# A change to a kernel

A Trainium2 kernel in Tile for eight cores. Each change is traced through the code before it is run; then its result is given, and at the end why.

## The inputs

From the reference program:

~~~python
D_MODEL = 1024
BATCH = 1
SEQ = 256
DEPTH = 1
DEC_BATCH = 1
DEC_SEQ = 1024
PAST_LEN = 128
N_META = 16
GRID_W = 64
HEAD_DIM = 64
ATTN_WIDTH = D_MODEL // 2
N_Q_HEADS = ATTN_WIDTH // HEAD_DIM
N_KV_HEADS = N_Q_HEADS // 4
Q_PER_KV = N_Q_HEADS // N_KV_HEADS
KV_WIDTH = N_KV_HEADS * HEAD_DIM
FOURIER_WIDTH = D_MODEL // 2
N_FOURIER_GROUPS = 4
FOURIER_GROUP = FOURIER_WIDTH // N_FOURIER_GROUPS
D_FF = -(-(8 * D_MODEL) // (3 * 256)) * 256
IN_WIDTH = ATTN_WIDTH + 2 * KV_WIDTH + FOURIER_WIDTH + 2 * D_MODEL
ROPE_AXIS_DIM = HEAD_DIM // 2
ROPE_THETA = 10000.0
Q_BLOCK = 128
EPS = 1e-6
kernel_name = "hybrid_fnet_gqa_axial_rope_encoder"
_drawn_inputs = setup_float32
def setup_float32(seed: int = 0) -> dict:
    key = jax.random.key(0)
    ks = jax.random.split(key, 14)
    def w(k, shape, fan_in, extra=1.0):
        return jax.random.normal(k, shape, jnp.float32) * (fan_in ** -0.5) * extra
    def gain(k, shape):
        return 1.0 + 0.02 * jax.random.normal(k, shape, jnp.float32)
    return {
        "x_prompt": jax.random.normal(ks[0], (BATCH, SEQ, D_MODEL), jnp.float32),
        "x_sample": jax.random.normal(ks[1], (DEC_BATCH, DEC_SEQ, D_MODEL), jnp.float32),
        "meta_tokens": jax.random.normal(ks[2], (N_META, D_MODEL), jnp.float32),
        "norm_mix_g": gain(ks[3], (DEPTH, D_MODEL)),
        "w_in": w(ks[4], (DEPTH, D_MODEL, IN_WIDTH), D_MODEL),
        "q_norm_g": gain(ks[5], (DEPTH, HEAD_DIM)),
        "k_norm_g": gain(ks[6], (DEPTH, HEAD_DIM)),
        "w_attn_o": w(ks[7], (DEPTH, ATTN_WIDTH, D_MODEL), ATTN_WIDTH),
        "w_four_o": w(ks[8], (DEPTH, FOURIER_WIDTH, D_MODEL), FOURIER_WIDTH),
        "w_out": w(ks[9], (DEPTH, D_MODEL, D_MODEL), D_MODEL),
        "norm_ffn_g": gain(ks[10], (DEPTH, D_MODEL)),
        "w_ffn_in": w(ks[11], (DEPTH, D_MODEL, 2 * D_FF), D_MODEL),
        "w_ffn_out": w(ks[12], (DEPTH, D_FF, D_MODEL), D_FF),
        "final_norm_g": gain(ks[13], (D_MODEL,)),
    }
def setup_float32(seed=0):
    import zlib
    import numpy as np
    out = dict(_drawn_inputs(seed))
    spreads = {}
    factors = {'norm_mix_g': 6.827,
     'q_norm_g': 8.0,
     'k_norm_g': 8.0,
     'norm_ffn_g': 4.168,
     'final_norm_g': 2.739}
    for name, (base, spread) in spreads.items():
        noise = np.random.default_rng([zlib.crc32(name.encode()), seed]).standard_normal(out[name].shape)
        drawn = base * np.exp(spread * noise) if base else spread * noise
        out[name] = __import__('jax').numpy.asarray(drawn.astype(out[name].dtype))
    for name, factor in factors.items():
        out[name] = (out[name] * factor).astype(out[name].dtype)
    return out
def setup_inputs():
    return {k: jnp.asarray(v).astype(jnp.bfloat16) for k, v in setup_float32(0).items()}
~~~

## The kernel

This version passes the check below. Parts that the changes do not touch are left out, as marked.

~~~python
import numpy as np
import ml_dtypes
from concourse import mybir
import concourse.bass as bass
from concourse.libnrt import PhysicalAddress, get_dma_mask_from_physical, logical_to_physical_core_id
A8 = ("core_a", "core_b", "hbm")
BF = mybir.dt.bfloat16
F16 = mybir.dt.float16
F32 = mybir.dt.float32
ACT = mybir.ActivationFunctionType
ALU = mybir.AluOpType
AX = mybir.AxisListType
NT = 160
NX = 176
GROUPS = [list(range(8))]
# ... lines 16 to 19 left out
    ident = np.eye(128)
    ones = np.ones((128, 128))
# ... lines 22 to 24 left out
    perm = np.zeros((128, 128))
    perm[d, np.where(d % 32 < 16, d + 16, d - 16)] = 1.0
    a2 = 2 * np.pi * (np.outer(d, d) % 128) / 128
    swap = np.zeros((128, 128))
# ... lines 29 to 32 left out
    css = np.zeros((8, 128, 8, 256))
    csm = np.zeros((8, 16, 320))
    csp = np.zeros((8, 128, 2, 64))
    for r in range(8):
        ts = 128 * r + np.arange(128)
# ... lines 38 to 48 left out
        cs = np.concatenate([np.cos(an), np.sin(an)], 1) / np.sqrt(1040)
        css[r] = cs[16:].reshape(8, 128, 256).transpose(1, 0, 2)
# ... lines 51 to 54 left out
        cs = np.concatenate([np.cos(an), np.sin(an)], 1) / np.sqrt(272)
        csp[r] = cs[16:].reshape(2, 128, 64).transpose(1, 0, 2)
# ... lines 57 to 62 left out
    return dict(pid=pa.pnc, routing_id=pa.rid, dma_engine_mask=get_dma_mask_from_physical(arm.pa.phys, phys))
def chunks(n, c):
    return [(i, min(c, n - i)) for i in range(0, n, c)]
def kernel(tc, ins, outs):
# ... lines 67 to 71 left out
    css_d = nc.inline_tensor(css_n, name="c_css")
    csm_d = nc.inline_tensor(csm_n, name="c_csm")
    csp_d = nc.inline_tensor(csp_n, name="c_csp")
    pid = nc.sync.partition_id()
    ET = mybir.EngineType
    PE, V, A, G, SP = nc.tensor, nc.vector, nc.scalar, nc.gpsimd, nc.sync
    NA = 96
    NB = 64
    from contextlib import ExitStack
    with ExitStack() as es:
        cp = es.enter_context(tc.tile_pool(name="cp", bufs=1))
        wk = es.enter_context(tc.tile_pool(name="wk", bufs=2))
        pp = es.enter_context(tc.tile_pool(name="pp", bufs=1, space=bass.MemoryType.PSUM))
        wp = es.enter_context(tc.tile_pool(name="wp", bufs=1))
        es.enter_context(tc.manual_schedule(engines={ET.PE, ET.DVE, ET.Activation, ET.Pool, ET.SP}))
        def pA(shape, dt=F32, name="pa", tag="A"):
            return pp.tile(shape, dt, name=name, tag=tag, bufs=2)
        xs = cp.tile([128, 1024], BF, name="xs", tag="xs")
        xp = cp.tile([48, 1024], BF, name="xp", tag="xp")
        cb = cp.tile([128, 3, 128], BF, name="cb")
        cf = cp.tile([128, 5, 128], F16, name="cf")
        gal = cp.tile([32, 128], BF, name="gal")
        V.memset(gal[:], 0.0)
        SP.dma_start(out=xs[:], in_=ins["x_sample"][0])
# ... lines 96 to 108 stand in the diff
        blk = cb[:, 2, :]
        perm = cf[:, 0, :]
        identh = cf[:, 3, :]
        swap = cf[:, 4, :]
        w_in = ins["w_in"][0].rearrange("(k p) f -> p k f", p=128)
        w_kv = wp.tile([128, 8, 256], BF, name="w_kv")
        SP.dma_start(out=w_kv[:], in_=w_in[:, :, 512:768])
        w_q = wp.tile([128, 8, 512], BF, name="w_q", tag="ring", bufs=7)
        SP.dma_start(out=w_q[:], in_=w_in[:, :, 0:512])
        rope = cp.tile([128, 2, NX], F16, name="rope")
        SP.dma_start(out=rope[:], in_=rope_d[bass.ds(pid, 1)].squeeze(0))
        w_f = wp.tile([128, 8, 512], BF, name="w_f", tag="late2")
# ... lines 121 to 128 stand in the diff
        fs = cp.tile([128, 512], BF, name="fs")
        fp = cp.tile([32, 512], BF, name="fp")
        vfm = cp.tile([16, 640], BF, name="vfm")
        kA = cp.tile([128, 8, 2, NT], F16, name="kA", tag="kA")
        vA = cp.tile([128, 8, 128], BF, name="vA")
        vP = cp.tile([32, 8, 128], BF, name="vP")
        fA = cp.tile([128, 8, 512], BF, name="fA", tag="fA")
        fP = cp.tile([32, 8, 512], BF, name="fP", tag="fP")
        vQ = cp.tile([128, 2, 128], BF, name="vQ")
        fQ = cp.tile([128, 2, 512], BF, name="fQ")
        sqd = wk.tile([128, 1024], BF, name="sqd", tag="P")
        sqe = wk.tile([48, 1024], BF, name="sqe", tag="P")
        ssx = cp.tile([128, 2], F32, name="ssx")
# ... lines 142 to 178 stand in the diff
                s.src, s.nb, s.w, s.gi, s.out, s.tg = src, nb, width, gi, out, tg
                t = lambda dt, n: wk.tile([128, nb, width], dt, name=n + "%d" % nb, bufs=1)
                s.sq, s.ln, s.rs = t(BF, "sqk"), t(F32, "lnk"), t(F32, "rsk")
                s.qn, s.t1, s.t2 = t(F16, "qn"), t(F32, "t1"), t(F32, "t2")
            def a_sq(s):
                A.activation(s.sq[:], s.src, ACT.Square)
            def p_sum(s):
                s.ps = pA([128, s.nb, s.w], F32, "psn", s.tg)
                PE.matmul(s.ps[:], lhsT=blk, rhs=s.sq[:], start=True, stop=True)
            def a_rs(s):
                A.activation(s.ln[:], s.ps[:], ACT.Ln, bias=eps[:], scale=1.0 / 64)
                A.activation(s.rs[:], s.ln[:], ACT.Exp, scale=-0.5)
            def v_qn(s):
                V.tensor_tensor(out=s.qn[:], in0=s.src, in1=s.rs[:], op=ALU.mult)
            def p_perm(s):
                s.pr = pA([128, s.nb, s.w], F32, "psr", s.tg)
                PE.matmul(s.pr[:], lhsT=perm, rhs=s.qn[:], start=True, stop=True)
            def v_out(s):
                for b in range(s.nb):
                    V.scalar_tensor_tensor(out=s.t1[:, b, :], in0=s.qn[:, b, :], scalar=g[:, 24 + s.gi:25 + s.gi], in1=rope[:, 0, 0:s.w], op0=ALU.mult, op1=ALU.mult)
                for b in range(s.nb):
                    V.scalar_tensor_tensor(out=s.t2[:, b, :], in0=s.pr[:, b, :], scalar=gpm[:, s.gi:s.gi + 1], in1=rope[:, 1, 0:s.w], op0=ALU.mult, op1=ALU.mult)
# ... lines 201 to 301 stand in the diff
            for m in range(mn):
                mm = m0 + m
                for k in range(8):
                    PE.matmul(pg[:, m, :], lhsT=w_g[mm // 4][:, k, (mm % 4) * 128:(mm % 4) * 128 + 128], rhs=hT[:, k, 0:NT], start=(k == 0), stop=(k == 7))
            return lambda: A.activation(tg[:, m0:m0 + mn, :], pg[:, 0:mn, :], ACT.Tanh, scale=0.5)
# ... lines 307 to 319 stand in the diff
            S[h] = pA([128, 1024], F32, "S", "S")
            for c in range(2):
                PE.matmul(S[h][:, c * 512:c * 512 + 512], lhsT=qT[64 * lo:64 * lo + 64, j, 0:128], rhs=kA[64 * lo:64 * lo + 64, c * 4:c * 4 + 4, kv ^ lo, 0:128], start=True, stop=True)
        def v_max(h):
            st[h] = wk.tile([128, 8], F32, name="st", bufs=4)
            V.reduce_max(st[h][:, 0:1], S[h][:], axis=AX.X)
            V.tensor_scalar(out=st[h][:, 1:2], in0=st[h][:, 0:1], scalar1=mm_[:, h % 2, h // 2:h // 2 + 1], scalar2=-0.125, op0=ALU.max, op1=ALU.mult)
        def a_exp(h):
            kv, b = h // 4, h % 4
            if b == 0:
                PT[kv] = wk.tile([128, 8, 4, 128], BF, name="PT", bufs=1)
                PM[kv] = wk.tile([128, 4, 16], BF, name="PM")
            P[h] = wk.tile([128, 1024], BF, name="P")
            A.activation(P[h][:], S[h][:], ACT.Exp, bias=st[h][:, 1:2], scale=0.125, accum_out=st[h][:, 2:3])
            A.activation(PM[kv][:, b, :], smS[:, h % 2, h // 2, :], ACT.Exp, bias=st[h][:, 1:2], scale=0.125, accum_out=st[h][:, 3:4])
        def v_norm(h):
            kv, b = h // 4, h % 4
            V.tensor_tensor(out=st[h][:, 4:5], in0=st[h][:, 2:3], in1=st[h][:, 3:4], op=ALU.add)
            V.reciprocal(out=st[h][:, 5:6], in_=st[h][:, 4:5])
            V.tensor_scalar(out=P[h][:], in0=P[h][:], scalar1=st[h][:, 5:6], scalar2=None, op0=ALU.mult)
            V.tensor_scalar(out=PM[kv][:, b, :], in0=PM[kv][:, b, :], scalar1=st[h][:, 5:6], scalar2=None, op0=ALU.mult)
        def pe_t(h):
            TT[h] = pA([128, 8, 128], BF, "TT", "T")
            for c in range(8):
                PE.transpose(TT[h][:, c, :], P[h][:, c * 128:c * 128 + 128], ident)
        def ev_t(h, act):
            kv, b = h // 4, h % 4
            if act:
# ... lines 348 to 392 stand in the diff
            for c in range(2):
                PE.matmul(pf[:, 256:320], lhsT=fQ[:, c, fc], rhs=csp[:, c, :], start=(c == 0), stop=False)
            PE.matmul(pf[:, 256:320], lhsT=vfm[:, 128 + 128 * j:256 + 128 * j], rhs=csm[:, 256:320], start=False, stop=True)
            ab = wk.tile([128, 320], BF, name="ab")
            V.tensor_copy(out=ab[:], in_=pf[:])
            return ab
        def fourier_b(j, ab):
            py = pA([128, NT], F32, "py", "T")
            PE.matmul(py[:, 0:128], lhsT=cf[:, 1, :], rhs=ab[:, 0:128], start=True, stop=False)
            PE.matmul(py[:, 0:128], lhsT=cf[:, 2, :], rhs=ab[:, 128:256], start=False, stop=True)
            PE.matmul(py[:, 128:160], lhsT=cf[:, 1, :], rhs=ab[:, 256:288], start=True, stop=False)
            PE.matmul(py[:, 128:160], lhsT=cf[:, 2, :], rhs=ab[:, 288:320], start=False, stop=True)
            V.tensor_copy(out=yT[:, j, :], in_=py[:])
        class Prompt:
            def __init__(s, kv):
# ... lines 408 to 414 stand in the diff
                s.st = wk.tile([128, 8], F32, name="st", bufs=4)
                V.reduce_max(s.st[:, 0:1], s.S[:], axis=AX.X)
                V.tensor_scalar(out=s.st[:, 1:2], in0=s.st[:, 0:1], scalar1=-0.125, scalar2=None, op0=ALU.mult)
                s.P = wk.tile([128, 272], BF, name="Pp")
                A.activation(s.P[:], s.S[:], ACT.Exp, bias=s.st[:, 1:2], scale=0.125, accum_out=s.st[:, 2:3])
# ... lines 420 to 426 stand in the diff
                s.PT = wk.tile([128, 3, 128], BF, name="PTp")
                A.copy(out=s.PT[:, 0:2], in_=T[:, 0:2])
# ... lines 429 to 453 stand in the diff
            pa = pA([128, 3, NT], F32, "pao", "A")
            pb_ = pA([128, 3, NT], F32, "pfo2", "S")
            for m in range(mn):
                cs = slice((m0 + m) * 128, (m0 + m) * 128 + 128)
                for k in range(4):
# ... lines 459 to 461 left out
            for m in range(mn):
                cs = slice((m0 + m) * 128, (m0 + m) * 128 + 128)
# ... lines 464 to 472 left out
        CH = chunks(11, 2)
        wfi = []
        for j, (m0, mn) in enumerate(CH):
# ... lines 476 to 480 left out
        wf2 = []
        for j in range(4):
            t = wp.tile([128, 11, 256], BF, name="wf2", tag="ring", bufs=7)
            SP.dma_start(out=t[:], in_=w_f2[:, :, 256 * j:256 * j + 256])
            wf2.append(t)
        x2 = cp.tile([128, 8, NT], F32, name="x2")
        xg2 = cp.tile([128, 8, NT], BF, name="xg2", tag="css")
        sq2 = cp.tile([128, 8, NT], BF, name="sq2", tag="xn")
        px = [pA([128, 3, NT], F32, "px", t) for t in "TSS"]
        CX = chunks(8, 3)
        for k0, kn in ((0, 8),):
            for i, (m0, mn) in enumerate(CX):
# ... lines 493 to 513 stand in the diff
                p = peer(arm, (arm.logical % 8) ^ 1)
                n = bin(p["dma_engine_mask"]).count("1")
                cc.remote_dma(dst, src, remote_sem=sem, **p)
            cc.wait_inc(sem, n, acquire=[dst])
        def ffn_in(own, j):
            m0, mn = CH[j]
# ... lines 520 to 526 left out
            def evac():
                sg = wk.tile([128, 2, NT], BF, name="sg")
                rb = rr2[:, 1 - own, :].unsqueeze(1).to_broadcast([128, mn, NT])
                gn = wk.tile([128, 2, NT], F32, name="gn")
                un = wk.tile([128, 2, NT], BF, name="un")
                V.tensor_tensor(out=gn[:, 0:mn], in0=pg[:, 0:mn], in1=rb, op=ALU.mult)
                A.activation(sg[:, 0:mn], gn[:, 0:mn], ACT.Silu)
# ... lines 534 to 597 stand in the diff
                    cc.remote_dma(dst[:, r, :], src, remote_sem=sem, **peer(arm, 0))
                    if r == 0:
                        n = 0
                        for q in range(8):
                            lg = arm.logical - arm.logical % 8 + q
# ... lines 603 to 616 stand in the diff
~~~

## The check

Each version is built for the chip and then run in the instruction-level simulator with its race detector on. The run must end, and the outputs must be finite and agree with the reference within bounds. A version can fail by a data race, a semaphore race, a deadlock, NaN or inf, wrong values, a read of memory that it has not written, or a refusal by the build. The simulator fills memory that was never written with NaN and refuses most reads of bytes that still belong to an earlier tile. Tile gives a tile its slot at its first write; tiles of one tag take their slots in the order in which the code first writes them, while other ready work may be reordered; a deadlock over slots is found when the kernel is built.

## Change 1, to the kernel above

~~~diff
--- before.py
+++ after.py
@@ -96,13 +96,13 @@
         A.dma_start(out=xp[0:32], in_=ins["x_prompt"][0])
         A.dma_start(out=xp[32:48], in_=ins["meta_tokens"][:, :])
         SP.dma_start(out=cb[:], in_=cb_d[:, :].rearrange("p (a b) -> p a b", a=3))
+        for i, nm in enumerate(("q_norm_g", "k_norm_g")):
+            for h in range(2):
+                SP.dma_start(out=gal[24 + i:25 + i, 64 * h:64 * h + 64], in_=ins[nm][:, :])
         SP.dma_start(out=cf[:], in_=cf_d[:, :].rearrange("p (a b) -> p a b", a=5))
         for i, nm in enumerate(("norm_mix_g", "norm_ffn_g", "final_norm_g")):
             a = ins[nm][0] if nm != "final_norm_g" else ins[nm]
-            (A if i == 0 else G).dma_start(out=gal[8 * i:8 * i + 8], in_=a.rearrange("(k p) -> k p", p=128))
-        for i, nm in enumerate(("q_norm_g", "k_norm_g")):
-            for h in range(2):
-                G.dma_start(out=gal[24 + i:25 + i, 64 * h:64 * h + 64], in_=ins[nm][:, :])
+            A.dma_start(out=gal[8 * i:8 * i + 8], in_=a.rearrange("(k p) -> k p", p=128))
         A.preload_act_table_set("natural_log_exp_and_others")
         ident = cb[:, 0, :]
         ones = cb[:, 1, :]
@@ -121,8 +121,11 @@
         SP.dma_start(out=w_f[:], in_=w_in[:, :, 768:1280])
         eps = cp.tile([128, 1], F32, name="eps")
         V.memset(eps[:], 1e-6)
-        mh = cp.tile([128, NT], F32, name="mh")
+        mh = cp.tile([128, 2], F32, name="mh")
         V.memset(mh[:], -0.5)
+        onef = cp.tile([128, 128], F32, name="onef")
+        G.memset(onef[:], 1.0)
+        idf = cp.tile([128, 128], F32, name="idf")
         kk = cp.tile([128, 2, NX], F16, name="kk")
         vs = cp.tile([128, 128], BF, name="vs")
         vp = cp.tile([32, 128], BF, name="vp")
@@ -142,37 +145,40 @@
         rx = cp.tile([128, 2], F32, name="rx")
         xn = cp.tile([128, 1024], F16, name="xn", tag="xn")
         xpn = cp.tile([48, 1024], F16, name="xpn", tag="xpn")
+        V.memset(ssx[:], 1.0)
         A.activation(sqd[:], xs[:], ACT.Square, accum_out=ssx[:, 0:1])
         V.scalar_tensor_tensor(out=sqe[:], in0=xp[:], scalar=1.0, in1=xp[:], op0=ALU.mult, op1=ALU.mult, accum_out=ssx[0:48, 1:2])
-        V.tensor_scalar(out=rx[0:48, 1:2], in0=ssx[0:48, 1:2], scalar1=1024e-6, scalar2=None, op0=ALU.add)
-        G.tensor_tensor(out=rx[0:48, 1:2], in0=rx[0:48, 1:2], in1=mh[0:48, 0:1], op=ALU.pow)
-        V.tensor_scalar(out=rx[:, 0:1], in0=ssx[:, 0:1], scalar1=1024e-6, scalar2=None, op0=ALU.add)
-        G.tensor_tensor(out=rx[:, 0:1], in0=rx[:, 0:1], in1=mh[:, 0:1], op=ALU.pow)
+        V.tensor_scalar(out=rx[:], in0=ssx[:], scalar1=1.0 / 1024, scalar2=1e-6, op0=ALU.mult, op1=ALU.add)
+        G.tensor_tensor(out=rx[:], in0=rx[:], in1=mh[:], op=ALU.pow)
         xT = cp.tile([128, 8, NX], BF, name="xT", tag="xT")
-        ptx = pA([128, 8, 256], BF, "ptx", "S")
-        for k in range(8):
-            PE.transpose(ptx[:, k, 0:128], xs[:, k * 128:(k + 1) * 128], ident)
-            PE.transpose(ptx[:, k, 128:176], xp[:, k * 128:(k + 1) * 128], ident[0:48, 0:48])
-        V.tensor_scalar(out=xn[:], in0=xs[:], scalar1=rx[:, 0:1], scalar2=32.0, op0=ALU.mult, op1=ALU.mult)
-        V.tensor_scalar(out=xpn[:], in0=xp[:], scalar1=rx[0:48, 1:2], scalar2=32.0, op0=ALU.mult, op1=ALU.mult)
-        ptg = pA([128, 32], BF, "ptg", "T")
-        PE.transpose(ptg[:], gal[:], ident[0:32, 0:32])
+        for hf in range(2):
+            ptx = pA([128, 4, 256], BF, "ptx", "S")
+            for k in range(4):
+                kx = 4 * hf + k
+                PE.transpose(ptx[:, k, 0:128], xs[:, kx * 128:(kx + 1) * 128], ident)
+                PE.transpose(ptx[:, k, 128:176], xp[:, kx * 128:(kx + 1) * 128], ident[0:48, 0:48])
+            A.copy(out=xT[:, 4 * hf:4 * hf + 4], in_=ptx[:, :, 0:NX])
         g = cp.tile([128, 32], F32, name="g")
         gb = cp.tile([128, 2], F16, name="gb")
+        ptg = pA([128, 32], BF, "ptg", "S")
+        PE.transpose(ptg[:], gal[:], ident[0:32, 0:32])
+        V.tensor_scalar(out=xn[:, 0:512], in0=xs[:, 0:512], scalar1=rx[:, 0:1], scalar2=None, op0=ALU.mult)
+        V.tensor_scalar(out=xpn[:, 0:512], in0=xp[:, 0:512], scalar1=rx[0:48, 1:2], scalar2=None, op0=ALU.mult)
         V.tensor_copy(out=g[:], in_=ptg[:])
-        pth = pA([128, 8, 256], F16, "pth", "S")
-        for k in range(8):
-            PE.transpose(pth[:, k, 0:128], xn[:, k * 128:(k + 1) * 128], identh)
-            PE.transpose(pth[:, k, 128:176], xpn[:, k * 128:(k + 1) * 128], identh[0:48, 0:48])
+        V.tensor_scalar(out=xn[:, 512:1024], in0=xs[:, 512:1024], scalar1=rx[:, 0:1], scalar2=None, op0=ALU.mult)
+        V.tensor_scalar(out=xpn[:, 512:1024], in0=xp[:, 512:1024], scalar1=rx[0:48, 1:2], scalar2=None, op0=ALU.mult)
         hT = cp.tile([128, 8, NX], F16, name="hT")
-        for k in range(8):
-            if k % 2:
-                A.activation(hT[:, k, :], pth[:, k, 0:NX], ACT.Copy, scale=g[:, k:k + 1])
-            else:
-                V.tensor_scalar(out=hT[:, k, :], in0=pth[:, k, 0:NX], scalar1=g[:, k:k + 1], scalar2=None, op0=ALU.mult)
+        for q in range(4):
+            pth = pA([128, 2, 256], F16, "pth", "AT"[q % 2])
+            for k in range(2):
+                kx = 2 * q + k
+                PE.transpose(pth[:, k, 0:128], xn[:, kx * 128:(kx + 1) * 128], identh)
+                PE.transpose(pth[:, k, 128:176], xpn[:, kx * 128:(kx + 1) * 128], identh[0:48, 0:48])
+            A.activation(hT[:, 2 * q, :], pth[:, 0, 0:NX], ACT.Copy, scale=g[:, 2 * q:2 * q + 1])
+            V.tensor_scalar(out=hT[:, 2 * q + 1, :], in0=pth[:, 1, 0:NX], scalar1=g[:, 2 * q + 1:2 * q + 2], scalar2=None, op0=ALU.mult)
         gpm = cp.tile([128, 2], F32, name="gpm")
         V.tensor_copy(out=gb[:], in_=ptg[:, 24:26])
-        pgp = pA([128, 2], F32, "pgp", "T")
+        pgp = pA([128, 2], F32, "pgp", "S")
         qT = cp.tile([128, 4, NT], F16, name="qT")
         class Rope:
             def __init__(s, src, nb, width, gi, out, tg):
@@ -201,101 +207,7 @@
                 V.tensor_tensor(out=s.out, in0=s.t1[:], in1=s.t2[:], op=ALU.add)
         cc_cm = tc.collective(replica_groups=GROUPS, shared_outs=[kA[:], vA[:], vP[:], fA[:], fP[:]], sems=5)
         cc = cc_cm.__enter__()
-        pk = pA([128, 1, NX], F32, "pk", "A")
-        for k in range(8):
-            PE.matmul(pk[:, 0, :], lhsT=w_kv[:, k, 0:128], rhs=hT[:, k, :], start=(k == 0), stop=(k == 7))
-        PE.matmul(pgp[:], lhsT=perm, rhs=gb[:], start=True, stop=True)
-        V.tensor_copy(out=gpm[:], in_=pgp[:])
-        def q_block(p, b2, b):
-            for k in range(8):
-                PE.matmul(p[:, b2, :], lhsT=w_q[:, k, 128 * b:128 * b + 128], rhs=hT[:, k, 0:NT], start=(k == 0), stop=(k == 7))
-        rk = Rope(pk[:], 1, NX, 1, kk[:, 0:1, :], "T")
-        rk.a_sq()
-        pv = []
-        for i, (t0, tn) in enumerate(((0, 128), (128, 48))):
-            p = pA([128, 128], F32, "pv", "S")
-            pv.append(p)
-            for k in range(8):
-                PE.matmul(p[0:tn], lhsT=hT[:, k, t0:t0 + tn], rhs=w_kv[:, k, 128:256], start=(k == 0), stop=(k == 7))
-            if i == 0:
-                rk.p_sum()
-        rk.a_rs()
-        rk.v_qn()
-        rk.p_perm()
-        A.copy(out=vs[:], in_=pv[0][:])
-        A.copy(out=vp[:], in_=pv[1][0:32])
-        A.copy(out=vfm[:, 0:128], in_=pv[1][32:48])
-        pq0 = pA([128, 2, NT], F32, "pq", "A")
-        q_block(pq0, 0, 0)
-        rk.v_out()
-        psw = pA([128, NX], F32, "psw", "T")
-        PE.matmul(psw[:], lhsT=swap, rhs=kk[:, 0, :], start=True, stop=True)
-        V.tensor_copy(out=kk[:, 1, :], in_=psw[:])
-        RP = "R p f -> S p R f"
-        i0 = cc.remote_dma_broadcast_einops(kA[:], kk[:, :, 0:NT], remote_sem=cc.sems[0], repeat="R p a f -> S p R a f")
-        i1 = cc.remote_dma_broadcast_einops(vA[:], vs[:], remote_sem=cc.sems[1], repeat=RP)
-        i2 = cc.remote_dma_broadcast_einops(vP[:], vp[:], remote_sem=cc.sems[2], repeat=RP)
-        css = cp.tile([128, 8, 256], F16, name="css", tag="css")
-        G.memset(css[0:1, 0, 0:2], 0.0)
-        SP.dma_start(out=css[:], in_=css_d[bass.ds(pid, 1)].squeeze(0))
-        csm = cp.tile([16, 320], F16, name="csm")
-        SP.dma_start(out=csm[:], in_=csm_d[bass.ds(pid, 1)].squeeze(0))
-        csp = cp.tile([128, 2, 64], F16, name="csp")
-        SP.dma_start(out=csp[:], in_=csp_d[bass.ds(pid, 1)].squeeze(0))
         w_g = [wp.tile([128, 8, 512], BF, name="w_g%d" % i, tag="ring", bufs=7) for i in range(4)]
-        for i in range(4):
-            SP.dma_start(out=w_g[i][:], in_=w_in[:, :, 1280 + 512 * i:1792 + 512 * i])
-        q_block(pq0, 1, 1)
-        r0 = Rope(pq0[:], 2, NT, 0, qT[:, 0:2, :], "T")
-        r0.a_sq()
-        pq1 = pA([128, 2, NT], F32, "pq", "A")
-        q_block(pq1, 0, 2)
-        r0.p_sum()
-        r0.a_rs()
-        q_block(pq1, 1, 3)
-        r0.v_qn()
-        r0.p_perm()
-        pf0 = pA([128, 512], F32, "pf", "S")
-        for k in range(8):
-            PE.matmul(pf0[:], lhsT=hT[:, k, 0:128], rhs=w_f[:, k, :], start=(k == 0), stop=(k == 7))
-        r0.v_out()
-        r1 = Rope(pq1[:], 2, NT, 0, qT[:, 2:4, :], "T")
-        r1.a_sq()
-        r1.p_sum()
-        r1.a_rs()
-        pf1 = pA([128, 512], F32, "pf", "S")
-        for k in range(8):
-            PE.matmul(pf1[0:48], lhsT=hT[:, k, 128:176], rhs=w_f[:, k, :], start=(k == 0), stop=(k == 7))
-            if k == 3:
-                r1.v_qn()
-                r1.p_perm()
-        A.copy(out=fs[:], in_=pf0[:])
-        r1.v_out()
-        A.copy(out=fp[:], in_=pf1[0:32])
-        A.copy(out=vfm[:, 128:640], in_=pf1[32:48])
-        i3 = cc.remote_dma_broadcast_einops(fA[:], fs[:], remote_sem=cc.sems[3], repeat=RP)
-        i4 = cc.remote_dma_broadcast_einops(fP[:], fp[:], remote_sem=cc.sems[4], repeat=RP)
-        w_aof = wp.tile([128, 2, 4, 1024], BF, name="w_aof", tag="late1")
-        w_ao = w_aof[:, 0]
-        w_fo = w_aof[:, 1]
-        G.memset(w_aof[0:1, :, 0, 0:2], 0.0)
-        for s_, n_, d_ in zip(cc.sems, (i0, i1, i2, i3, i4), (kA, vA, vP, fA, fP)):
-            cc.wait_inc(s_, n_, acquire=[d_[:]])
-        cc_cm.__exit__(None, None, None)
-        A.copy(out=xT[:], in_=ptx[:, :, 0:NX])
-        qP = cp.tile([128, 4, 32], F16, name="qP")
-        for kv in range(2):
-            for lo in range(2):
-                A.dma_start(out=qP[64 * kv:64 * kv + 64].rearrange("p (bb l) q -> p bb l q", l=2)[:, :, lo, :], in_=qT[64 * lo:64 * lo + 64, 2 * kv:2 * kv + 2, 128:160])
-        for a in range(4):
-            SP.dma_start(out=vQ[32 * a:32 * a + 32, :, :], in_=vP[:].rearrange("p (b a) f -> p b a f", a=4)[:, :, a, :])
-        for h in range(2):
-            SP.dma_start(out=w_aof[64 * h:64 * h + 64, 0], in_=ins["w_attn_o"][0, 256 * h:256 * h + 256, :].rearrange("(b d) f -> d b f", d=64))
-        SP.dma_start(out=w_aof[:, 1], in_=ins["w_four_o"][0].rearrange("(k p) f -> p k f", p=128))
-        for a in range(4):
-            SP.dma_start(out=fQ[32 * a:32 * a + 32, :, :], in_=fP[:].rearrange("p (b a) f -> p b a f", a=4)[:, :, a, :])
-        w_o = wp.tile([128, 8, 1024], BF, name="w_o", tag="late2")
-        SP.dma_start(out=w_o[:], in_=ins["w_out"][0].rearrange("(k p) f -> p k f", p=128))
         tg = cp.tile([128, 16, NT], BF, name="tg")
         def gates(m0, mn):
             pg = pA([128, 3, NT], F32, "pg", "A")
@@ -307,13 +219,6 @@
         oT = cp.tile([128, 4, NT], BF, name="oT")
         mm_ = cp.tile([128, 2, 4], F32, name="mm_")
         smS = cp.tile([128, 2, 4, 16], F32, name="smS")
-        for lo in range(2):
-            sm = pA([128, 4, 16], F32, "sm", "A")
-            for j in range(4):
-                kv = j // 2
-                PE.matmul(sm[:, j, :], lhsT=qT[64 * lo:64 * lo + 64, j, 0:128], rhs=kk[64 * lo:64 * lo + 64, kv ^ lo, 160:176], start=True, stop=True)
-            V.reduce_max(mm_[:, lo, :], sm[:], axis=AX.X)
-            V.tensor_copy(out=smS[:, lo], in_=sm[:])
         S, P, PM, PT, st, TT = {}, {}, {}, {}, {}, {}
         def pe_s(h):
             lo, kv, j = h % 2, h // 4, h // 2
@@ -348,45 +253,130 @@
                 A.copy(out=PT[kv][:, 3:8, b, :], in_=TT[h][:, 3:8, :])
             else:
                 V.tensor_copy(out=PT[kv][:, 0:3, b, :], in_=TT[h][:, 0:3, :])
+        PTm = {}
+        def pv_m(kv):
+            pm = pA([16, 4, 128], BF, "pm", "T")
+            for b in range(4):
+                PE.transpose(pm[:, b, :], PM[kv][:, b, :], ident)
+            PTm[kv] = wk.tile([16, 4, 128], BF, name="PTm")
+            A.copy(out=PTm[kv][:], in_=pm[:])
         def pv_out(kv):
             lo = 64 * kv
-            pm = pA([16, 4, 128], BF, "pm", "A")
-            for b in range(4):
-                PE.transpose(pm[:, b, :], PM[kv][:, b, :], ident)
-            PTm = wk.tile([16, 4, 128], BF, name="PTm")
-            A.copy(out=PTm[:], in_=pm[:])
-            po = pA([128, 4, 128], F32, "po", "A")
+            po = pA([128, 4, 128], F32, "po", "A" if kv == 0 else "S")
             for c in range(8):
                 PE.matmul(po[lo:lo + 64], lhsT=vA[:, c, lo:lo + 64], rhs=PT[kv][:, c], start=(c == 0), stop=False)
-            PE.matmul(po[lo:lo + 64], lhsT=vfm[:, lo:lo + 64], rhs=PTm[:], start=False, stop=True)
+            PE.matmul(po[lo:lo + 64], lhsT=vfm[:, lo:lo + 64], rhs=PTm[kv][:], start=False, stop=True)
             A.copy(out=oT[lo:lo + 64, :, 0:128], in_=po[lo:lo + 64])
+        pk = pA([128, 1, NX], F32, "pk", "A")
+        for k in range(8):
+            PE.matmul(pk[:, 0, :], lhsT=w_kv[:, k, 0:128], rhs=hT[:, k, :], start=(k == 0), stop=(k == 7))
+        PE.matmul(pgp[:], lhsT=perm, rhs=gb[:], start=True, stop=True)
+        V.tensor_copy(out=gpm[:], in_=pgp[:])
+        G.tensor_copy(out=idf[:], in_=ident)
+        def q_block(p, b2, b):
+            for k in range(8):
+                PE.matmul(p[:, b2, :], lhsT=w_q[:, k, 128 * b:128 * b + 128], rhs=hT[:, k, 0:NT], start=(k == 0), stop=(k == 7))
+        rk = Rope(pk[:], 1, NX, 1, kk[:, 0:1, :], "T")
+        rk.a_sq()
+        pv = pA([128, 2, 512], F32, "pv", "S")
+        for i, (t0, tn) in enumerate(((0, 128), (128, 48))):
+            for k in range(8):
+                PE.matmul(pv[0:tn, i, 0:128], lhsT=hT[:, k, t0:t0 + tn], rhs=w_kv[:, k, 128:256], start=(k == 0), stop=(k == 7))
+            if i == 0:
+                rk.p_sum()
+        rk.a_rs()
+        rk.v_qn()
+        A.copy(out=vs[:], in_=pv[:, 0, 0:128])
+        A.copy(out=vp[:], in_=pv[0:32, 1, 0:128])
+        A.copy(out=vfm[:, 0:128], in_=pv[32:48, 1, 0:128])
+        pq0 = pA([128, 2, NT], F32, "pq", "A")
+        q_block(pq0, 0, 0)
+        rk.p_perm()
+        q_block(pq0, 1, 1)
+        rk.v_out()
+        psw = pA([128, NX], F32, "psw", "T")
+        PE.matmul(psw[:], lhsT=swap, rhs=kk[:, 0, :], start=True, stop=True)
+        V.tensor_copy(out=kk[:, 1, :], in_=psw[:])
+        RP = "R p f -> S p R f"
+        i0 = cc.remote_dma_broadcast_einops(kA[:], kk[:, :, 0:NT], remote_sem=cc.sems[0], repeat="R p a f -> S p R a f")
+        i1 = cc.remote_dma_broadcast_einops(vA[:], vs[:], remote_sem=cc.sems[1], repeat=RP)
+        i2 = cc.remote_dma_broadcast_einops(vP[:], vp[:], remote_sem=cc.sems[2], repeat=RP)
+        for s_, n_, d_ in zip(cc.sems, (i0, i1, i2), (kA, vA, vP)):
+            cc.wait_inc(s_, n_, acquire=[d_[:]])
+        css = cp.tile([128, 8, 256], F16, name="css", tag="css")
+        G.memset(css[0:1, 0, 0:2], 0.0)
+        SP.dma_start(out=css[:], in_=css_d[bass.ds(pid, 1)].squeeze(0))
+        csm = cp.tile([16, 320], F16, name="csm")
+        SP.dma_start(out=csm[:], in_=csm_d[bass.ds(pid, 1)].squeeze(0))
+        csp = cp.tile([128, 2, 64], F16, name="csp")
+        SP.dma_start(out=csp[:], in_=csp_d[bass.ds(pid, 1)].squeeze(0))
+        for i in range(4):
+            SP.dma_start(out=w_g[i][:], in_=w_in[:, :, 1280 + 512 * i:1792 + 512 * i])
+        def pe_sm(kv):
+            for lo in range(2):
+                sm = pA([128, 2, 16], F32, "sm", "T")
+                for j in range(2):
+                    PE.matmul(sm[:, j, :], lhsT=qT[64 * lo:64 * lo + 64, 2 * kv + j, 0:128], rhs=kk[64 * lo:64 * lo + 64, kv ^ lo, 160:176], start=True, stop=True)
+                V.reduce_max(mm_[:, lo, 2 * kv:2 * kv + 2], sm[:], axis=AX.X)
+                V.tensor_copy(out=smS[:, lo, 2 * kv:2 * kv + 2], in_=sm[:])
+        r0 = Rope(pq0[:], 2, NT, 0, qT[:, 0:2, :], "T")
+        r0.a_sq()
+        pq1 = pA([128, 2, NT], F32, "pq", "A")
+        q_block(pq1, 0, 2)
+        r0.p_sum()
+        r0.a_rs()
+        q_block(pq1, 1, 3)
+        r0.v_qn()
+        pf0 = pA([128, 512], F32, "pf", "S")
+        for k in range(8):
+            PE.matmul(pf0[:], lhsT=hT[:, k, 0:128], rhs=w_f[:, k, :], start=(k == 0), stop=(k == 7))
+            if k == 1:
+                r0.p_perm()
+        r0.v_out()
+        r1 = Rope(pq1[:], 2, NT, 0, qT[:, 2:4, :], "T")
+        r1.a_sq()
+        A.copy(out=fs[:], in_=pf0[:])
+        r1.p_sum()
+        pf1 = pA([128, 512], F32, "pf", "A")
+        for k in range(8):
+            PE.matmul(pf1[0:48], lhsT=hT[:, k, 128:176], rhs=w_f[:, k, :], start=(k == 0), stop=(k == 7))
         pe_s(0)
-        pe_s(1)
+        pe_sm(0)
+        r1.a_rs()
         v_max(0)
         a_exp(0)
-        m0 = 0
-        for i in range(8):
-            if i + 1 < 8:
-                v_max(i + 1)
-            if i >= 1:
-                ev_t(i - 1, False)
-            v_norm(i)
-            ta = gates(m0, 2)
-            m0 += 2
-            if i + 1 < 8:
-                a_exp(i + 1)
-            if i + 2 < 8:
-                pe_s(i + 2)
-            ta()
-            if i == 4:
-                pv_out(0)
-            pe_t(i)
-            ev_t(i, True)
-        ev_t(7, False)
+        A.copy(out=fp[:], in_=pf1[0:32])
+        A.copy(out=vfm[:, 128:640], in_=pf1[32:48])
+        r1.v_qn()
+        r1.p_perm()
+        pe_s(1)
+        r1.v_out()
+        i3 = cc.remote_dma_broadcast_einops(fA[:], fs[:], remote_sem=cc.sems[3], repeat=RP)
+        i4 = cc.remote_dma_broadcast_einops(fP[:], fp[:], remote_sem=cc.sems[4], repeat=RP)
+        w_aof = wp.tile([128, 2, 4, 1024], BF, name="w_aof", tag="late1")
+        w_ao = w_aof[:, 0]
+        w_fo = w_aof[:, 1]
+        G.memset(w_aof[0:1, :, 0, 0:2], 0.0)
+        for s_, n_, d_ in zip(cc.sems[3:], (i3, i4), (fA, fP)):
+            cc.wait_inc(s_, n_, acquire=[d_[:]])
+        cc_cm.__exit__(None, None, None)
+        qP = cp.tile([128, 4, 32], F16, name="qP")
+        for kv in range(2):
+            for lo in range(2):
+                A.dma_start(out=qP[64 * kv:64 * kv + 64].rearrange("p (bb l) q -> p bb l q", l=2)[:, :, lo, :], in_=qT[64 * lo:64 * lo + 64, 2 * kv:2 * kv + 2, 128:160])
+        for a in range(4):
+            SP.dma_start(out=vQ[32 * a:32 * a + 32, :, :], in_=vP[:].rearrange("p (b a) f -> p b a f", a=4)[:, :, a, :])
+        for h in range(2):
+            SP.dma_start(out=w_aof[64 * h:64 * h + 64, 0], in_=ins["w_attn_o"][0, 256 * h:256 * h + 256, :].rearrange("(b d) f -> d b f", d=64))
+        SP.dma_start(out=w_aof[:, 1], in_=ins["w_four_o"][0].rearrange("(k p) f -> p k f", p=128))
+        for a in range(4):
+            SP.dma_start(out=fQ[32 * a:32 * a + 32, :, :], in_=fP[:].rearrange("p (b a) f -> p b a f", a=4)[:, :, a, :])
+        w_o = wp.tile([128, 8, 1024], BF, name="w_o", tag="late2")
+        SP.dma_start(out=w_o[:], in_=ins["w_out"][0].rearrange("(k p) f -> p k f", p=128))
         yT = cp.tile([128, 4, NT], BF, name="yT")
         def fourier_a(j):
             fc = slice(128 * j, 128 * j + 128)
-            pf = pA([128, 320], F32, "pfo", "S")
+            pf = pA([128, 320], F32, "pfo", "A")
             for c in range(8):
                 PE.matmul(pf[:, 0:256], lhsT=fA[:, c, fc], rhs=css[:, c, :], start=(c == 0), stop=False)
             PE.matmul(pf[:, 0:256], lhsT=vfm[:, 128 + 128 * j:256 + 128 * j], rhs=csm[:, 0:256], start=False, stop=True)
@@ -408,7 +398,7 @@
                 s.kv, s.lo = kv, 64 * kv
             def s1(s):
                 lo = s.lo
-                s.S = pA([128, 272], F32, "Sp", "A")
+                s.S = pA([128, 272], F32, "Sp", "S")
                 lq = qP[lo:lo + 64].rearrange("p b q -> p (b q)")
                 PE.matmul(s.S[:, 0:256], lhsT=lq, rhs=kA[lo:lo + 64, :, 0, 128:160], start=True, stop=True)
                 PE.matmul(s.S[:, 256:272], lhsT=lq, rhs=kk[lo:lo + 64, 0, 160:176], start=True, stop=True)
@@ -420,7 +410,7 @@
             def s2(s):
                 V.reciprocal(out=s.st[:, 3:4], in_=s.st[:, 2:3])
                 V.tensor_scalar(out=s.P[:], in0=s.P[:], scalar1=s.st[:, 3:4], scalar2=None, op0=ALU.mult)
-                T = pA([128, 3, 128], BF, "Tp", "A")
+                T = pA([128, 3, 128], BF, "Tp", "T")
                 PE.transpose(T[:, 0, :], s.P[:, 0:128], ident)
                 PE.transpose(T[:, 1, :], s.P[:, 128:256], ident)
                 PE.transpose(T[0:16, 2, :], s.P[:, 256:272], ident)
@@ -429,25 +419,50 @@
                 A.copy(out=s.PT[0:16, 2], in_=T[0:16, 2])
             def s3(s):
                 lo = s.lo
-                po = pA([128, 4, 32], F32, "pop", "A")
+                po = pA([128, 4, 32], F32, "pop", "S")
                 for c in range(2):
                     PE.matmul(po[lo:lo + 64], lhsT=vQ[:, c, lo:lo + 64], rhs=s.PT[:, c, :], start=(c == 0), stop=False)
                 PE.matmul(po[lo:lo + 64], lhsT=vfm[:, lo:lo + 64], rhs=s.PT[0:16, 2, :], start=False, stop=True)
                 A.copy(out=oT[lo:lo + 64, :, 128:160], in_=po[lo:lo + 64])
         pr0, pr1 = Prompt(0), Prompt(1)
-        pr0.s1()
+        pe_sm(1)
+        m0 = 0
+        for i in range(8):
+            if i + 1 < 8:
+                v_max(i + 1)
+            if i >= 1:
+                ev_t(i - 1, False)
+            v_norm(i)
+            ta = gates(m0, 2)
+            m0 += 2
+            if i + 1 < 8:
+                a_exp(i + 1)
+            if i + 2 < 8:
+                pe_s(i + 2)
+            ta()
+            if i == 4:
+                pv_out(0)
+            pe_t(i)
+            if i == 3:
+                pv_m(0)
+            ev_t(i, True)
+            if i == 6:
+                pr0.s1()
+            if i == 7:
+                pr1.s1()
+        ev_t(7, False)
         ab0 = fourier_a(0)
-        pr1.s1()
         pr0.s2()
+        pv_m(1)
+        ab1 = fourier_a(1)
+        pr1.s2()
         pv_out(1)
-        ab1 = fourier_a(1)
         fourier_b(0, ab0)
-        pr0.s3()
-        pr1.s2()
         ab2 = fourier_a(2)
         fourier_b(1, ab1)
+        pr0.s3()
+        ab3 = fourier_a(3)
         pr1.s3()
-        ab3 = fourier_a(3)
         fourier_b(2, ab2)
         mg = cp.tile([128, 8, NT], BF, name="mg", tag="mg")
         for i, (m0, mn) in enumerate(chunks(8, 3)):
@@ -493,21 +508,22 @@
                 for m in range(mn):
                     cs = slice((m0 + m) * 128, (m0 + m) * 128 + 128)
                     for k in range(k0, k0 + kn):
-                        PE.matmul(px[i][:, m, :], lhsT=w_o[:, k, cs], rhs=mg[:, k, :], start=(k == 0), stop=(k == 7), skip_group_check=True)
-                if 1:
-                    V.scalar_tensor_tensor(out=x2[:, m0:m0 + mn, :], in0=px[i][:, 0:mn], scalar=0.5, in1=xT[:, m0:m0 + mn, 0:NT], op0=ALU.mult, op1=ALU.add)
-                    for m in range(m0, m0 + mn):
-                        if m % 2:
-                            A.activation(xg2[:, m, :], x2[:, m, :], ACT.Copy, scale=g[:, 8 + m:9 + m])
-                        else:
-                            V.tensor_scalar(out=xg2[:, m, :], in0=x2[:, m, :], scalar1=g[:, 8 + m:9 + m], scalar2=None, op0=ALU.mult)
-        for i, (m0, mn) in enumerate(CX):
-            A.activation(sq2[:, m0:m0 + mn, :], x2[:, m0:m0 + mn, :], ACT.Square)
+                        PE.matmul(px[i][:, m, :], lhsT=w_o[:, k, cs], rhs=mg[:, k, :], start=(k == 0), stop=(k == 7))
+                V.scalar_tensor_tensor(out=x2[:, m0:m0 + mn, :], in0=px[i][:, 0:mn], scalar=0.5, in1=xT[:, m0:m0 + mn, 0:NT], op0=ALU.mult, op1=ALU.add)
+                V.tensor_tensor(out=xg2[:, m0:m0 + mn, :], in0=x2[:, m0:m0 + mn, :], in1=g[:, 8 + m0:8 + m0 + mn].unsqueeze(2).to_broadcast([128, mn, NT]), op=ALU.mult)
+                A.activation(sq2[:, m0:m0 + mn, :], x2[:, m0:m0 + mn, :], ACT.Square)
         xr = cp.tile([128, 8, NT], BF, name="xr")
         rr2 = cp.tile([128, 2, NT], F32, name="rr2")
-        u2 = cp.tile([128, NT], F32, name="u2")
-        rcv = {n: cp.tile([128, 8, n], BF, name="rcv%d" % n) for n in (NA, NB)}
-        pb = {NA: cp.tile([128, 8, NA], BF, name="pbA", tag="xT"), NB: cp.tile([128, 8, NB], BF, name="pbB", tag="xpn")}
+        rt2 = cp.tile([128, 2], F32, name="rt2")
+        dg = cp.tile([128, NT], F32, name="dg", tag="dg")
+        rcv = {}
+        pball = cp.tile([128, 1280], BF, name="pball", tag="kA")
+        pb = {}
+        for ph, n in ((0, NA), (1, NB)):
+            for hf in range(2):
+                rcv[ph, hf] = cp.tile([128, 4, n], BF, name="rcv%d%d" % (ph, hf))
+                o_ = ph * 768 + hf * 4 * n
+                pb[ph, hf] = pball[:, o_:o_ + 4 * n].rearrange("p (m t) -> p m t", m=4)
         acts = cp.tile([128, 11, 2, NT], BF, name="acts", tag="fA")
         def to_partner(cc, dst, src, sem):
             for arm in tc.SwitchCoreId([ET.Pool], n=256):
@@ -534,64 +550,36 @@
                 V.tensor_tensor(out=un[:, 0:mn], in0=pu[:, 0:mn], in1=rb, op=ALU.mult)
                 V.tensor_tensor(out=acts[:, m0:m0 + mn, 1 - own, :], in0=sg[:, 0:mn], in1=un[:, 0:mn], op=ALU.mult)
             return evac
-        with tc.collective(replica_groups=GROUPS, shared_outs=[xr[:], rr2[:, 1, :], rcv[NA][:], rcv[NB][:]], sems=4, alternate_barrier_sems=True) as cc:
+        CT = ((0, 128), (128, 32))
+        V.memset(rt2[:], 1.0)
+        with tc.collective(replica_groups=GROUPS, shared_outs=[xr[:], rr2[:, 1, :]], sems=2, alternate_barrier_sems=True) as cc:
             to_partner(cc, xr[:], xg2[:], cc.sems[0])
             e0 = ffn_in(1, 0)
-            pss = pA([128, NT], F32, "pss", "S")
-            for k in range(8):
-                PE.matmul(pss[:], lhsT=ones, rhs=sq2[:, k, :], start=(k == 0), stop=(k == 7))
-            V.tensor_scalar(out=u2[:], in0=pss[:], scalar1=1.0 / 1024, scalar2=1e-6, op0=ALU.mult, op1=ALU.add)
-            G.tensor_tensor(out=rr2[:, 0, :], in0=u2[:], in1=mh[:], op=ALU.pow)
+            pst = pA([128, 2], F32, "pst", "S")
+            for c, (t0, tn) in enumerate(CT):
+                for k in range(8):
+                    PE.matmul(pst[0:tn, c:c + 1], lhsT=sq2[:, k, t0:t0 + tn], rhs=ones[:, 0:1], start=(k == 0), stop=(k == 7))
+                V.tensor_scalar(out=rt2[0:tn, c:c + 1], in0=pst[0:tn, c:c + 1], scalar1=1.0 / 1024, scalar2=1e-6, op0=ALU.mult, op1=ALU.add)
+            G.tensor_tensor(out=rt2[:], in0=rt2[:], in1=mh[:], op=ALU.pow)
+            for c, (t0, tn) in enumerate(CT):
+                V.tensor_scalar(out=dg[0:tn, t0:t0 + tn], in0=idf[0:tn, 0:tn], scalar1=rt2[0:tn, c:c + 1], scalar2=None, op0=ALU.mult)
+            e1 = ffn_in(1, 1)
+            pr = pA([128, NT], F32, "pr", "S")
+            for c, (t0, tn) in enumerate(CT):
+                PE.matmul(pr[:, t0:t0 + tn], lhsT=onef[0:tn, :], rhs=dg[0:tn, t0:t0 + tn], start=True, stop=True)
+            A.copy(out=rr2[:, 0, :], in_=pr[:])
             to_partner(cc, rr2[:, 1, :], rr2[:, 0, :], cc.sems[1])
             e0()
-            for own in (1, 0):
-                for j in range(len(CH)):
-                    if own and j == 0:
-                        continue
-                    ffn_in(own, j)()
-            sq3 = cp.tile([128, 8, NT], BF, name="sq3", tag="xn")
-            xg3 = cp.tile([128, 8, NT], BF, name="xg3", tag="mg")
-            x3 = cp.tile([128, 8, NT], F32, name="x3", tag="fP")
-            osa = cp.tile([NA, 1024], BF, name="osa", tag="xs")
-            osb = cp.tile([NB, 1024], BF, name="osb", tag="xp")
-            oA = wp.tile([NA, 8, 1024], BF, name="oA", tag="late1")
-            oB = wp.tile([NB, 8, 1024], BF, name="oB", tag="late2")
-            def ffn_out(t0, tn, per, sem):
-                ts = slice(t0, t0 + tn)
-                tags = ("A", "T", "S")
-                for i, (m0, mn) in enumerate(chunks(8, per)):
-                    py = pA([128, per, 2, tn], F32, "pyo", tags[i % 3])
-                    for m in range(mn):
-                        mm = m0 + m
-                        for k in range(11):
-                            PE.matmul(py[:, m], lhsT=wf2[mm // 2][:, k, 128 * (mm % 2):128 * (mm % 2) + 128], rhs=acts[:, k, :, ts], start=(k == 0), stop=(k == 10))
-                    A.copy(out=pb[tn][:, m0:m0 + mn, :], in_=py[:, 0:mn, 1, :])
-                    V.tensor_tensor(out=x2[:, m0:m0 + mn, ts], in0=py[:, 0:mn, 0, :], in1=x2[:, m0:m0 + mn, ts], op=ALU.add)
-                to_partner(cc, rcv[tn][:], pb[tn][:], sem)
-            def x3_of(t0, tn):
-                ts = slice(t0, t0 + tn)
-                V.tensor_tensor(out=x3[:, :, ts], in0=x2[:, :, ts], in1=rcv[tn][:], op=ALU.add)
-                A.activation(sq3[:, :, ts], x3[:, :, ts], ACT.Square)
-                for m in range(8):
-                    V.tensor_scalar(out=xg3[:, m, ts], in0=x3[:, m, ts], scalar1=g[:, 16 + m:17 + m], scalar2=None, op0=ALU.mult)
-            def out_of(t0, tn, dst):
-                ts = slice(t0, t0 + tn)
-                ps = pA([128, 1], F32, "sst", "A")
-                for k in range(8):
-                    PE.matmul(ps[0:tn], lhsT=sq3[:, k, ts], rhs=ones[:, 0:1], start=(k == 0), stop=(k == 7))
-                u = wk.tile([128, 2], F32, name="ut")
-                V.tensor_scalar(out=u[0:tn, 0:1], in0=ps[0:tn], scalar1=1.0 / 1024, scalar2=1e-6, op0=ALU.mult, op1=ALU.add)
-                G.tensor_tensor(out=u[0:tn, 1:2], in0=u[0:tn, 0:1], in1=mh[0:tn, 0:1], op=ALU.pow)
-                pt = pA([128, 8, 128], BF, "pt", "T")
-                for k in range(8):
-                    PE.transpose(pt[0:tn, k, :], xg3[:, k, ts], ident)
-                ptf = pt[0:tn].rearrange("p a b -> p (a b)")
-                V.tensor_scalar(out=dst[:, 0:512], in0=ptf[:, 0:512], scalar1=u[0:tn, 1:2], scalar2=None, op0=ALU.mult)
-                A.activation(dst[:, 512:1024], ptf[:, 512:1024], ACT.Copy, scale=u[0:tn, 1:2])
-            ffn_out(0, NA, 2, cc.sems[2])
-            x3_of(0, NA)
-            ffn_out(NA, NB, 4, cc.sems[3])
-        with tc.collective(replica_groups=GROUPS, shared_outs=[oA[:], oB[:]], sems=2, alternate_barrier_sems=True) as cc:
+            e1()
+        sq3 = cp.tile([128, 8, NT], BF, name="sq3", tag="xn")
+        xg3 = cp.tile([128, 8, NT], BF, name="xg3", tag="mg")
+        x3 = cp.tile([128, 8, NT], F32, name="x3", tag="fP")
+        os_ = {0: cp.tile([NA, 1024], BF, name="osa", tag="xs"), 1: cp.tile([NB, 1024], BF, name="osb", tag="xp")}
+        oA = wp.tile([NA, 8, 1024], BF, name="oA", tag="late1")
+        oB = wp.tile([NB, 8, 1024], BF, name="oB", tag="late2")
+        TS = ((0, NA), (NA, NB))
+        so = outs[1][0].rearrange("(r p) f -> p r f", p=128)
+        with tc.collective(replica_groups=GROUPS, shared_outs=[r_[:] for r_ in rcv.values()] + [oA[:], oB[:]], sems=6, alternate_barrier_sems=True) as cc:
             def to_first(dst, src, sem):
                 for arm in tc.SwitchCoreId([ET.Pool], n=256):
                     r = arm.logical % 8
@@ -603,14 +591,74 @@
                             ph = logical_to_physical_core_id(lg, arm.node_id_4 & 1, trn_type="TRN2")
                             n += bin(get_dma_mask_from_physical(ph, arm.pa.phys)).count("1")
                         cc.wait_inc(sem, n, acquire=[dst[:]])
-            out_of(0, NA, osa)
-            to_first(oA, osa[:], cc.sems[0])
-            x3_of(NA, NB)
-            out_of(NA, NB, osb)
-            to_first(oB, osb[:], cc.sems[1])
-        so = outs[1][0].rearrange("(r p) f -> p r f", p=128)
-        with tc.If(pid == 0):
-            SP.dma_start(out=so[0:NA], in_=oA[:])
+            def out_mm(ph, m0, mn, tag):
+                t0, tn = TS[ph]
+                hf = m0 // 4
+                py = pA([128, mn, 2, tn], F32, "pyo", tag)
+                for m in range(mn):
+                    mm = m0 + m
+                    for k in range(11):
+                        PE.matmul(py[:, m], lhsT=wf2[mm // 2][:, k, 128 * (mm % 2):128 * (mm % 2) + 128], rhs=acts[:, k, :, t0:t0 + tn], start=(k == 0), stop=(k == 10))
+                A.copy(out=pb[ph, hf][:, m0 - 4 * hf:m0 - 4 * hf + mn, :], in_=py[:, :, 1, :])
+                return lambda: V.tensor_tensor(out=x2[:, m0:m0 + mn, t0:t0 + tn], in0=py[:, :, 0, :], in1=x2[:, m0:m0 + mn, t0:t0 + tn], op=ALU.add)
+            def send(ph, hf):
+                to_partner(cc, rcv[ph, hf][:], pb[ph, hf], cc.sems[2 * ph + hf])
+            def x3_of(ph, hf):
+                t0, tn = TS[ph]
+                sl = (slice(None), slice(4 * hf, 4 * hf + 4), slice(t0, t0 + tn))
+                V.tensor_tensor(out=x3[sl], in0=x2[sl], in1=rcv[ph, hf][:], op=ALU.add)
+                A.activation(sq3[sl], x3[sl], ACT.Square)
+                V.tensor_tensor(out=xg3[sl], in0=x3[sl], in1=g[:, 16 + 4 * hf:20 + 4 * hf].unsqueeze(2).to_broadcast([128, 4, tn]), op=ALU.mult)
+            pss, ptt, uu = {}, {}, {}
+            def sum_mm(ph, hf):
+                t0, tn = TS[ph]
+                if hf == 0:
+                    pss[ph] = pA([128, 1], F32, "sst", "T")
+                    ptt[ph] = pA([128, 8, 128], BF, "pt", "T")
+                    uu[ph] = wk.tile([128, 2], F32, name="ut")
+                for k in range(4 * hf, 4 * hf + 4):
+                    PE.matmul(pss[ph][0:tn], lhsT=sq3[:, k, t0:t0 + tn], rhs=ones[:, 0:1], start=(k == 0), stop=(k == 7))
+                for k in range(4 * hf, 4 * hf + 4):
+                    PE.transpose(ptt[ph][0:tn, k, :], xg3[:, k, t0:t0 + tn], ident)
+            def finish(ph):
+                t0, tn = TS[ph]
+                u = uu[ph]
+                V.tensor_scalar(out=u[0:tn, 0:1], in0=pss[ph][0:tn], scalar1=1.0 / 1024, scalar2=1e-6, op0=ALU.mult, op1=ALU.add)
+                G.tensor_tensor(out=u[0:tn, 1:2], in0=u[0:tn, 0:1], in1=mh[0:tn, 0:1], op=ALU.pow)
+                ptf = ptt[ph][0:tn].rearrange("p a b -> p (a b)")
+                V.tensor_scalar(out=os_[ph][:, 0:576], in0=ptf[:, 0:576], scalar1=u[0:tn, 1:2], scalar2=None, op0=ALU.mult)
+                A.activation(os_[ph][:, 576:1024], ptf[:, 576:1024], ACT.Copy, scale=u[0:tn, 1:2])
+            for own in (1, 0):
+                for j in range(len(CH)):
+                    if own and j < 2:
+                        continue
+                    ffn_in(own, j)()
+            out_mm(0, 0, 2, "A")()
+            out_mm(0, 2, 2, "S")()
+            send(0, 0)
+            out_mm(0, 4, 2, "A")()
+            x3_of(0, 0)
+            out_mm(0, 6, 2, "S")()
+            send(0, 1)
+            sum_mm(0, 0)
+            ad = out_mm(1, 0, 4, "A")
+            x3_of(0, 1)
+            ad()
+            send(1, 0)
+            sum_mm(0, 1)
+            ad = out_mm(1, 4, 4, "S")
+            finish(0)
+            x3_of(1, 0)
+            to_first(oA, os_[0][:], cc.sems[4])
+            ad()
+            send(1, 1)
+            with tc.If(pid == 0):
+                SP.dma_start(out=so[0:NA], in_=oA[:])
+            sum_mm(1, 0)
+            x3_of(1, 1)
+            sum_mm(1, 1)
+            finish(1)
+            to_first(oB, os_[1][:], cc.sems[5])
         with tc.If(pid == 0):
             SP.dma_start(out=so[NA:128], in_=oB[0:32])
             SP.dma_start(out=outs[0][0].rearrange("(r p) f -> p r f", p=32), in_=oB[32:64])
~~~

### Trace

1. Hunks in order.
 - Gain loads move to SP and ACT queues (`gal`).
 - `mh` shrinks to [128,2]; `onef` and `idf` are new.
 - `ssx`/`rx` become one pass; `ptx` is split in two; `ptg`, `pth`, `pgp` change PSUM tags; `xT` is copied early.
 - Projection and first collective move below the attention helpers; `pv` becomes one two-bank tile; waits split 3+2; `pe_sm(kv)` and `pv_m` are new.
 - Prompt and Fourier tiles swap tags; the attention loop moves below the Fourier and Prompt helpers.
 - `xg2` uses a broadcast multiply; `rcv`/`pb` split into halves, `pball` in tag "kA".
 - rr2 comes through `pst`, `dg`, `pr`; two FFN evacuations are held.
 - The output is re-pipelined in one six-semaphore collective with `oA`, `oB` inside.

2. Is any byte of `gal`, `ssx`, `rt2` unwritten? `V.memset(gal[:], 0.0)` stays in front; the loads fill rows 0..25. `V.memset(ssx[:], 1.0)` covers column 1 of partitions 48..127, so `rx[:]` is finite over [128,2]. `V.memset(rt2[:], 1.0)` does likewise for rows 32..127 of column 1. The formula changes from (sum+1024e-6)^-0.5 × 32 to (sum/1024+1e-6)^-0.5, which is the same number. All remaining `mh` reads are [128,2] or column 0.

3. PSUM sizes. S holds [128,1024] F32, two banks, two slots: four banks. A and T are one bank each, two slots. New tiles: `pv` 2×512×4 = 4096 B in S; `pth` 1024 B; `pyo` 2·2·96·4 = 1536 B in phase 0 and 4·2·64·4 = 2048 B in phase 1; `ptt` 2048 B in T. All fit; the total stays at eight banks.

4. S sequence at the start: ptx0, ptx1, ptg, pgp, pv, pf0, S0, S1. ptg needs ptx0, freed by `A.copy(out=xT[...])`. pgp needs ptx1, freed by the second copy. pv needs ptg, whose last read is `V.tensor_copy(out=gb[:], in_=ptg[:, 24:26])`, before it. pf0 needs pgp, freed by the `gpm` copy. S0 needs pv, freed by three ACT copies. S1 needs pf0, freed by the `fs` copy. No cycle.

5. T sequence in the projection from r0 on: r0.ps, r0.pr, r1.ps, sm0, sm1, r1.pr. Can sm1 deadlock, as it takes r1.ps's slot and `r1.a_rs()` is written after `pe_sm(0)`? ACT has `fs` copy, then Ln. Ln needs only `r1.p_sum()`, already earlier on PE. PE stalls at sm1 until Ln finishes, and Ln waits for nothing behind sm1. r1.pr takes sm0's slot, freed on VectorE before `r1.v_qn()`. The order is acyclic.

6. Are `kA` reads at `pe_s(0)` covered? `cc.wait_inc(s_, n_, acquire=[d_[:]])` for kA, vA, vP is now written before them. Pool then sends fA and fP after those three waits. Every core issues its three sends before waiting, so no core waits on one that waits on it. qT blocks 0:2 come from `r0.v_out()`, enough for h=0,1; `pe_sm(1)` follows `r1.v_out()`.

7. Attention loop. i=0: `v_max(1)` reads mm_ column 0, written by `pe_sm(0)`. i=3: `pe_t(3)`, then `pv_m(0)` reads PM[0] of all four b, normalised by `v_norm(0)` to `v_norm(3)`; pm takes TT[2]'s slot, read by ACT at i=2 and by `ev_t(2, False)` at the start of i=3. i=4: `pv_out(0)` precedes the first write of the single-buffer PT[1]. pe_t(4) takes pm's slot, freed by ACT at i=3 before `ev_t(3, True)`. i=6: Sp takes S6's slot, released by `a_exp(6)` at i=5. i=7: Sp takes S7's, released at i=6. `st` has four slots: pr0 takes st[4], pr1 takes st[5], both finished.

8. Tail: `ab` has two buffers; ab2 follows `fourier_b(0, ab0)`, ab3 follows `fourier_b(1, ab1)`. pv_out(1) in S takes a Prompt score slot already read by its exponential. Tp, pm, py rotate through T with their copies in order.

9. `pst`: column 0's group ends before column 1 starts, so the second bit clear harms nothing. The VectorE read of column 0 beside the PE write of column 1 shares a bank, where Tile serializes the engines. `pr` sums ones times a diagonal: pr[p,t] = rt2[t], the row the old code made. K=128 and K=32, float32 operands; both writes are single matmuls. The Trainium skill on PSUM says `first_mm` clears bits and not data, so the 128 earlier columns survive.

10. Can holding e0 and e1 deadlock? `rr2[:, 0, :]` comes from PE work behind `ffn_in(1, 1)`. The pg and pu tags are in left-out lines. One A and one T tile per call would fill both slots and leave S for pst and pr. The printed lines show no conflict; this is the open point.

11. `pball`: offsets 0, 384, 768, 1024, end 1280; 2560 B in kA's 5120 B. kA's last reads are the scores and Prompt.s1, long before. Each half is sent from disjoint columns. rcv totals 2560 B as before; SBUF growth is about 0.4 KiB net.

12. Last collective. `sum_mm(0,0)` takes both T slots, pss[0] and ptt[0]; out_mm uses only A and S; `finish(0)` frees T before `sum_mm(1,0)`. pss[0]'s open group owns its bank, so other groups cannot clear its bits. x2 for phase 1 half 0 is added by the first `ad()`, before `x3_of(1, 0)`; the second `ad()` precedes `x3_of(1, 1)`. Pool order on each core: sends 00, 01, 10, pow, to_first, send 11, pow, to_first. Core 0's wait for oA needs only earlier sends, the others' and its own, already matched by core 0. Semaphores 0..5 are each used once.

13. The early `so[0:NA]` copy reads oA after Pool's acquire on core 0, and on core 0 only. oA and oB take late1 and late2, last used by w_aof and w_o before this collective.

14. Forecast: no fault is shown. The riskiest new access is the wide reordering of kA use into the open collective, closed by the three early `wait_inc` lines. The residual risk is the FFN tags with two held evacuations. A pass is expected.

Verdict before the run: it passes the check (chance of passing: 75 in 100).

### Result

The version passed the check.

## Why change 1 passed

A near version read memory that it had not written, or went out of bounds:

~~~text
concourse.bass_interp.WorkerFailure: Worker process crashed during simulation: 6 (exit code 1)
Worker 6 raised RuntimeError: Attempt to read data for sbuf tensor kA_150 (id: 25) accessed memory that's uninitialized
~~~

From that version to this one:

~~~diff
--- before.py
+++ after.py
@@ -302,4 +302,6 @@
         i1 = cc.remote_dma_broadcast_einops(vA[:], vs[:], remote_sem=cc.sems[1], repeat=RP)
         i2 = cc.remote_dma_broadcast_einops(vP[:], vp[:], remote_sem=cc.sems[2], repeat=RP)
+        for s_, n_, d_ in zip(cc.sems, (i0, i1, i2), (kA, vA, vP)):
+            cc.wait_inc(s_, n_, acquire=[d_[:]])
         css = cp.tile([128, 8, 256], F16, name="css", tag="css")
         G.memset(css[0:1, 0, 0:2], 0.0)
@@ -356,5 +358,5 @@
         w_fo = w_aof[:, 1]
         G.memset(w_aof[0:1, :, 0, 0:2], 0.0)
-        for s_, n_, d_ in zip(cc.sems, (i0, i1, i2, i3, i4), (kA, vA, vP, fA, fP)):
+        for s_, n_, d_ in zip(cc.sems[3:], (i3, i4), (fA, fP)):
             cc.wait_inc(s_, n_, acquire=[d_[:]])
         cc_cm.__exit__(None, None, None)
~~~

The change moves the first reads of the shared buffers into the open collective: `pe_s(0)` takes `kA` as `rhs` while the broadcasts of `fA` and `fP` have not yet been written in the code. `kA` is filled by the pushes of all eight cores, so no instruction of this core writes the peers' parts. What orders the read is the declaration `cc.wait_inc(s_, n_, acquire=[d_[:]])` over `(i0, i1, i2)`, now placed right after the three sends and before `pe_s(0)`. The settled fact that decides is that `wait_inc` executes nothing by default; reads and writes of the acquired buffer wait for the count if they are written after it, and those written before it do not.

The near version kept the declarations for all five buffers in one loop just before `cc_cm.__exit__`, after `pe_s(0)` and `pe_s(1)`. Those matmuls were therefore bound to no count, and worker 6 stopped with "sbuf tensor kA_150 (id: 25) accessed memory that's uninitialized". The reader is likely the first score matmul; the message names the buffer, not the instruction.

`vA` is first read in `pv_out(0)`, in the loop, and `vP` in the `vQ` copies. `fA` and `fP` are first read after the second declaration, so `cc.sems[3:]` suffices for them.

On a chip. No chip run of this version is shown, and a pass in the simulator leaves that open.

The trace in hindsight. The forecast was right; step 6 decided it, quoting the early `wait_inc` before `pe_s(0)`. Its mechanism is false: "Pool then sends fA and fP after those three waits". By default the declaration holds no engine, so Pool's sends of fA and fP do not wait on it; later accesses to `kA`, `vA` and `vP` do. Steps 12 and 13 lean on the same mechanism in "Core 0's wait for oA" and "after Pool's acquire": the declaration in the arm holds no engine, and it is the later copy of `oA` on SP that waits for the count. Step 1 is false in "first collective move below the attention helpers": `cc_cm.__enter__()` stays above them, and the sends, the declarations and `cc_cm.__exit__` move. Step 8 holds: S runs S6, S7, Sp0, Sp1, po, then the two pop tiles, so `pv_out(1)` takes the slot of the first Prompt score. Step 10 rested on left-out lines for the tags of pg and pu, and the pass settles that the kernel builds. Step 11's net growth agrees with the diff: `onef`, `idf`, `dg` and `rt2` add 1672 bytes per partition, and `mh` and `u2` give back 1272.

To carry over. When a read of a remotely filled buffer moves earlier inside a collective, check that the `wait_inc` acquiring that buffer is written before the read, since an access written before it does not wait for the count.
